# A change to a kernel

A Trainium2 kernel in Tile. Each change is traced through the code before it is run; then its result is given, and at the end why.

## The inputs

From the reference program:

~~~python
D_MODEL = 1024
BATCH = 1
SEQ = 512
DEPTH = 2
GRID_W = 64
CTX_LEN = 256
N_AB = (DEPTH + 1) // 2
N_C = DEPTH // 2
A_HEADS = 8
A_KV_HEADS = 2
A_HEAD_DIM = 64
A_WIDTH = A_HEADS * A_HEAD_DIM
A_KV_WIDTH = A_KV_HEADS * A_HEAD_DIM
WINDOW = 128
Q_BLOCK = WINDOW
ROPE_BASE = 10000.0
B_WIDTH = D_MODEL // 2
CONV_W = 3
AB_IN_WIDTH = 2 * A_WIDTH + 2 * A_KV_WIDTH + 4 * B_WIDTH
AB_OUT_WIDTH = A_WIDTH + B_WIDTH
C_HEADS = 8
C_KEY_DIM = 128
C_VAL_DIM = D_MODEL // C_HEADS
C_F_WIDTH = C_HEADS * C_KEY_DIM
C_I_WIDTH = C_HEADS * C_VAL_DIM
C_IN_WIDTH = 3 * C_F_WIDTH + 2 * C_I_WIDTH
CHUNK = 32
DEEPNORM_ALPHA = (2 * DEPTH) ** 0.25
DEEPNORM_BETA = (8 * DEPTH) ** -0.25
LN_EPS = 1e-5
RMS_EPS = 1e-6
HEAD_DIM = 64
N_ATTN_HEADS = 8
N_KV_GROUPS = 2
GQA_RATIO = N_ATTN_HEADS // N_KV_GROUPS
ATTN_WIDTH = N_ATTN_HEADS * HEAD_DIM
N_MLP_GROUPS = 8
MLP_WIDTH = N_MLP_GROUPS * HEAD_DIM
MIX_WIDTH = ATTN_WIDTH + MLP_WIDTH
KV_WIDTH = N_KV_GROUPS * HEAD_DIM
N_BRANCH = 3
def setup_inputs(seed=0):
    out = dict(first_inputs(seed))
    for name, value in second_inputs(seed + 1).items():
        if name != "x":
            out[name + "_2"] = value
    return out
def setup_inputs(seed=0):
    import zlib
    import numpy as np
    out = dict(_drawn_inputs(seed))
    spreads = {}
    factors = {'ctx': 4.593,
     'sink_ab': 64.0,
     'gnorm_c': 8.0,
     'cmp_b1_2': 3.194,
     'gmlp_ln_g_2': 4.847,
     'gmlp_ln_b_2': 24.143,
     'conv_b_2': 2.672,
     'ple_norm_g_2': 7.341,
     'cmp_b2_2': 2.941}
    for name, (base, spread) in spreads.items():
        noise = np.random.default_rng([zlib.crc32(name.encode()), seed]).standard_normal(out[name].shape)
        drawn = base * np.exp(spread * noise) if base else spread * noise
        out[name] = __import__('jax').numpy.asarray(drawn.astype(out[name].dtype))
    for name, factor in factors.items():
        out[name] = (out[name] * factor).astype(out[name].dtype)
    return out
~~~

## The kernel

This version passes the check below. Parts that the changes do not touch are left out, as marked.

~~~python
import math
from contextlib import ExitStack
import numpy as np
import concourse.bass as bass
import concourse.tile as tile
from concourse import mybir
from concourse._compat import with_exitstack
F32 = mybir.dt.float32
F32R = mybir.dt.float32r
BF16 = mybir.dt.bfloat16
U8 = mybir.dt.uint8
AF = mybir.ActivationFunctionType
# ... lines 13 to 80 left out
def _pack(a):
# ... lines 82 to 100 left out
    for j in range(4):
        for b in (2304, 1280, 1792, 2816):
            cols.append(b + 128 * j + ar(128))
# ... lines 104 to 108 left out
    for h in range(8):
        for b in (1024, 2048, 0, 4096):
            cols.append(b + 128 * h + ar(128))
# ... lines 112 to 141 left out
    c.append(np.stack([_cols(a["c"][0]), _cols(a["c_ctx"])], 2).reshape(128, 16))
# ... lines 143 to 148 left out
    c.append(sk)
# ... lines 150 to 157 left out
class _Slots:
    def __init__(self, fill=()):
        self.fill, self.sides, self.debt = iter(fill), [], 0.0
    def side(self, steps):
        if next(steps, self) is not self:
            self.sides.append(steps)
# ... lines 164 to 169 left out
class _K:
    BANKS = {"mm": 2, "s": 3, "pt": 2, "o": 1}
# ... lines 172 to 181 left out
    def bk(self, tag, shape, name=None):
        return self.ps.tile(shape, F32, name=name or tag, tag=tag, bufs=self.BANKS[tag])
    def big(self, shape=(128, 512)):
        self.nbig += 1
        return self.bk(("mm", "mm", "s", "s", "s")[self.nbig % 5], list(shape), "bg")
# ... lines 187 to 213 left out
    def mm3(self, ps, w, x, k0=0, nk=8, first=True, last=True, c=128):
        for _ in self.mm3_steps(ps, w, x, range(k0, k0 + nk), first, last, c, k0):
# ... lines 216 to 293 left out
    def ada(self, b, tmp, tag="ada_sb", bufs=2):
# ... lines 295 to 306 left out
        pt = self.bk("pt", [128, 2, 128], "adat")
        for i in range(2):
            nc.tensor.transpose(pt[:, i, :], sb[:, 128 * i:128 * i + 128], self.ident)
        sums = tmp.tile([128, 2, 2], F32, name="ada_s", tag="ada_s", bufs=2)
        nc.vector.tensor_reduce(sums, pt.rearrange("p i (g j) -> p i j g", g=4)[:, :, 0:2, :], axis=AX.X, op=ALU.add)
# ... lines 312 to 319 left out
        to = self.h[:, 0:2, :].rearrange("p a b -> p (a b)")
# ... lines 321 to 344 left out
    def layer_norm(self, r, l, tmp, done):
        for _ in self.layer_norm_steps(r, l, tmp, done):
            pass
    def layer_norm_steps(self, r, l, tmp, done, total=None, bank="o", tag="nq"):
        nc = self.nc
        W = 256
# ... lines 351 to 355 left out
        mu = self.bk(bank, [128, W], "mu")
# ... lines 357 to 365 left out
        rs = self.rstd(sq, W, self.mean1k, LN_EPS / ALPHA ** 2, tmp, bank)
# ... lines 367 to 371 left out
    def sumsq(self, piece, W, tmp, tag="nq", fold=None):
        s = []
        for i in range(4):
            s.append(tmp.tile([128, 2, W], F32, name="nq", tag=tag, bufs=4))
# ... lines 376 to 384 left out
    def ab(self, sx, sc):
# ... lines 386 to 388 left out
        with ExitStack() as s1, ExitStack() as s2:
# ... lines 390 to 396 left out
            with ExitStack() as s3:
                dense = self.ab_dense(s3, hx, hc, qst, qc, kst, vt, sga, ob)
                next(dense)
                late = self.pool(s3, "ab_l")
                with self.tc.manual_schedule(engines={mybir.EngineType.PE}):
                    self.ab_units(late, qst, qc, kst, vt, sga, _Slots(dense))
# ... lines 403 to 418 left out
            latents = self.project8_steps(d["wo_ab"], self.operand(cx), [slice(0, S)], out, banks=["pt", "mm", "s", "s", "mm", "s", "s", "s"])
# ... lines 420 to 423 left out
            for _ in latents:
# ... lines 425 to 431 left out
    def ab_units(self, at, qst, qc, kst, vt, sga, slot):
        blocks = [(qc, n, S, []) for n in range(2)]
        for n in range(4):
            blocks.append((qst, n, 0, [(n + e, {-1: 1, 0: None, 1: 0}[e]) for e in (-1, 0, 1) if 0 <= n + e < 4]))
        units = [(blk, rp) for blk in blocks for rp in range(2)]
        last = None
        for unit in units + [None]:
# ... lines 439 to 444 left out
            if last:
                (_, n0, t0_, lb0), rp0, P = last
                keys = [4, 5] + [b for b, _ in lb0]
# ... lines 448 to 468 left out
    def turned(self, at, P, kk):
        nc = self.nc
        out = []
        for kb in kk:
            pt = self.bk("pt", [128, 512])
            for g in range(2):
                for i in range(2):
                    c = (2 * g + i) * 128
                    nc.tensor.transpose(pt[:, c:c + 128], P[g][:, i, kb * 128:(kb + 1) * 128], self.ident)
            out.append(at.tile([128, 512], F32, name="ptS", tag="ptS", bufs=3))
            self.nc.scalar.copy(out[-1], pt)
# ... lines 480 to 491 left out
    def ab_dense(self, st, hx, hc, qst, qc, kst, vt, sga, ob):
# ... lines 493 to 497 left out
        pss = [self.big() for _ in range(3)]
        psc = [self.big((128, 256)) for _ in range(2)] + [self.bk("pt", [128, 256])]
# ... lines 500 to 525 left out
        def proj(m):
            if m < 3:
                return ((pss[m], slice(0, S)), (psc[m], slice(S, T)))
            if m >= 9:
                for b in [b for _, b in zip(range(1), more)]:
                    self.ada_rest(b, at)
            if m < 6:
                w = self.wsplit(d["w_ab"][m])
                p, pc = self.big(), self.bk("pt", [128, 256])
            else:
                w = next(wq)
                p, pc = self.bk("mm", [128, S]), self.bk("mm", [128, 256])
# ... lines 538 to 560 left out
        for a, b in ((0, 4), (4, 6)):
            pv = self.bk("pt", [128, 4, 128])
# ... lines 563 to 602 left out
    def ab_unit(self, at, q, kst, rp, lb):
        nc = self.nc
        nb = len(lb)
        W = 256 + 128 * nb
        nr = 3 if nb else 2
        P = []
        for g in range(2):
# ... lines 610 to 617 left out
            if nb:
                parts.append((1, 256, lb[0][0] * 128, 128 * nb, [(i, m) for i, (_, m) in enumerate(lb) if m is not None],
# ... lines 620 to 651 left out
            P.append(p_)
# ... lines 653 to 655 left out
    def project8(self, *args):
        for _ in self.project8_steps(*args):
            pass
    def project8_steps(self, src, x, passes, evac, after=None, banks=None):
        for pi, sl in enumerate(passes):
# ... lines 661 to 676 left out
    def c_ctx(self, hc, norm):
        nc, d = self.nc, self.d
        xc = [lambda k, t=t: t[:, k, :] for t in hc]
        with ExitStack() as s2:
# ... lines 681 to 687 left out
            for h in range(8):
                pst = self.bk("s", [128, 2, 128])
                for dr in range(2):
                    next(steps, None)
                    next(steps, None)
                    p = self.bk("mm", [128, L])
# ... lines 694 to 708 left out
                    pt = self.bk("pt", [128, 2, 128])
                    for t in range(2):
                        nc.tensor.transpose(pt[:, t, :], kk[:, 128 * t:128 * t + 128], self.ident)
                    ks = tp.tile([128, 2, 128], F32, name="ks", tag="ks", bufs=3)
                    nc.scalar.copy(ks, pt)
# ... lines 714 to 717 left out
    def token_major(self, src, nn, xf, ts, bank, evac):
        nc = self.nc
        for n in range(nn):
            pss = [bank() for _ in ts]
# ... lines 722 to 731 left out
    def c_main(self, hx):
# ... lines 733 to 735 left out
        with ExitStack() as s2:
# ... lines 737 to 744 left out
            def proj(m):
                p = self.bk("mm", [128, S])
                self.mm3(p, self.wsplit(d["w_c"][m]), xx)
                return p
            for _ in self.head_in(0, tp, proj):
# ... lines 750 to 760 left out
    def head_in(self, h, tp, proj):
# ... lines 762 to 782 left out
        self.heads.append([KK, QQ, ff, kd, q])
        yield
    def head_gate(self, h, tp, proj):
# ... lines 786 to 789 left out
        self.heads[0].append(g)
# ... lines 791 to 827 left out
    def head_out(self, h, tp, iv):
# ... lines 829 to 833 left out
        for dr in range(2):
            pt = self.bk("pt", [128, 4, 128])
            for c in range(4):
                nc.tensor.transpose(pt[:, c, :], KK[:, dr, 128 * c:128 * c + 128], self.ident)
            kts.append(tp.tile([128, 4, 128], F32, name="kt", tag="kt", bufs=2))
            nc.scalar.copy(kts[dr], pt)
            nc.gpsimd.tensor_copy(st_[dr][:, 3 * dr, :], self.sctx[:, dr, h, :])
        for dr in range(2):
            order = [0, 1, 2, 3] if dr == 0 else [3, 2, 1, 0]
            pk = self.bk("pt", [128, 4, 128])
# ... lines 844 to 860 left out
        pt = self.bk("pt", [128, 4, 128])
        for c in range(4):
            nc.tensor.transpose(pt[:, c, :], on[:, c, :], self.ident)
        nc.vector.tensor_mul(self.oy[:, h, :], pt.rearrange("p a b -> p (a b)"), g)
    def c_out(self, cp):
# ... lines 866 to 868 left out
        for sl in HALVES:
# ... lines 870 to 872 left out
        kw = [[self.te.tile([128, 1024], F32R, name="kw", tag=t, bufs=b) for _ in range(2)]
              for t, b in (("kqc", 3), ("kq", 2), ("ff", 2))]
        for hf, sl in enumerate(HALVES):
            bank = ("o", "pt")[hf]
            total = cp.tile([128, 256], F32, name="total", tag="total", bufs=2)
            order = range(8)
            if hf:
                order = [*kept, *(m for m in range(8) if m not in kept)]
            for i, m in enumerate(order):
                w = (kept.pop(m) if m in kept else self.wsplit(self.d["wo_c"][m])) if hf or not 3 <= m < 6 else None
# ... lines 883 to 896 left out
            steps = self.layer_norm_steps(r, 1, cp, lambda k, xn: None, [total], bank, "lq")
# ... lines 898 to 902 left out
            self.norm_out(nrm, "pre_mix", 0, sl, sq, bank)
    def norm_in(self, *args):
        now(self.norm_in_steps(*args))
    def norm_in_steps(self, tmp, gain, l, sl):
# ... lines 907 to 909 left out
        for _ in range(4):
# ... lines 911 to 913 left out
    def norm_out(self, tmp, gain, l, sl, sq, bank="o", dst=None):
        pr = self.rstd(sq, sl.stop - sl.start, self.mean1k, NORM_EPS, tmp, bank)
        self.normed(tmp, pr, lambda k: self.h[:, k, sl], lambda k: self.c(gain, 8 * l + k), range(8), sl, dst)
    def scaled_in(self, gain, l, sl, dst=None, ks=range(8)):
# ... lines 918 to 929 left out
    def normed(self, tmp, pr, src, g, ks, sl, dst=None):
# ... lines 931 to 967 left out
    def group(self, srcs, banks, more=None, slot=None):
        pss = [self.bk(b, [128, S]) for _, b in zip(srcs, banks)]
        wq = self.wqueue([*srcs, *srcs])
        for sl in HALVES:
            x = [lambda k, t=t: t[:, k, sl] for t in self.a]
            for p in pss:
                for k, _ in enumerate(self.mm3_steps(p[:, sl], next(wq), x)):
# ... lines 975 to 979 left out
    def mixer(self, l, at):
# ... lines 981 to 995 left out
        with ExitStack() as sl_, ExitStack() as sg:
# ... lines 997 to 1016 left out
            if True:
                for hf in self.nsa(lp, qst, kst, kcst, vv, vcz, gt, cmask, slot):
                    slot.side(self.mix_norm(l, "attn_g", self.ao, 0, hf, True, 4 if hf else 2))
# ... lines 1020 to 1038 left out
                self.up = self.group([wu[i] for i in range(self.GROUP)], ("mm", "mm", "s", "s", "s", "pt", "pt"), slot=slot)
                assert not slot.sides
# ... lines 1041 to 1043 left out
    def mix_norm(self, l, gain, src, k0, hf, quick=False, wait=2):
        nc, tmp = self.nc, self.nrm
        sq = [tmp.tile([128, 2, 256], F32, name="msq", tag="nq", bufs=4) for _ in range(2)]
# ... lines 1047 to 1050 left out
        for _ in range(wait):
            yield
        pr = yield from self.rstd_steps([sq[0][:, 0, :]], 256, self.mean512, NORM_EPS * (1 if quick else 4), tmp, "pt")
        g = lambda k: self.c(gain, 4 * l + k - k0)
        if quick:
            return self.normed(tmp, pr, lambda k: src[:, k - k0, :], g, range(k0, k0 + 4), HALVES[hf])
        pr_ = tmp.tile([128, 256], F32, name="pr", tag="nt", bufs=4)
        nc.scalar.copy(pr_, pr)
        for k in range(k0, k0 + 4):
            t = tmp.tile([128, 256], F32, name="nt", tag="nt", bufs=4)
            nc.gpsimd.tensor_mul(t, src[:, k - k0, :], pr_)
            hi, lo = (x[:, k, HALVES[hf]] for x in self.a)
# ... lines 1063 to 1065 left out
    def mixer_in(self, l, at, gp, u, qst, kst, kcst, vv, vcz, gt):
# ... lines 1067 to 1071 left out
        ptt = lambda n, s: self.bk("pt", s, n)
# ... lines 1073 to 1095 left out
        with self.tc.issue_after(self.hold) if l else ExitStack():
            nc.vector.tensor_mul(ws, ws, tri[:, None, :].to_broadcast([128, 8, 128]))
        v = gp.tile([128, 4, S], F32, name="v")
        def proj(m, bank=self.big):
            p = bank()
# ... lines 1101 to 1127 left out
        zv = lambda ts, bank: self.token_major(d[f"w_zv{l}"], 1, lambda k, b, t: self.a[b][:, k, 128 * t:128 * t + 128], ts,
                                               bank, gln_evac)
        zv((0, 1), lambda: self.bk("mm", [128, 512]))
# ... lines 1131 to 1133 left out
        pg = self.bk("pt", [128, S])[0:24, :]
        gr = dict(zip(order, self.group([wi[m] for m in order], ("s", "s", "s", "mm", "mm"), (pg, wgs))))
# ... lines 1136 to 1171 left out
        def spatial(i, hf):
            p = self.bk("mm", [128, 2, 2, 128])
            for j in range(2):
                for c in range(2):
                    for e in range(2):
                        g = 4 * i + 2 * j + e
                        nc.tensor.matmul(p[64 * e:64 * e + 64, j, c, :], v[:, 2 * hf + c, 64 * g:64 * g + 64], ws[:, g, :],
# ... lines 1179 to 1181 left out
            x = u[:, 2 * i:2 * i + 2, HALVES[hf]].rearrange("p j (c t) -> p j c t", c=2)
            nc.gpsimd.tensor_mul(x, x, t)
            return 1200
        def rest(wq, slot):
            def ublock(j):
                p = self.bk("mm", [128, S])
# ... lines 1188 to 1191 left out
            pss = [self.bk("mm", [128, S]) for _ in range(2)]
# ... lines 1193 to 1205 left out
            for hf in range(2):
                for i in range(2):
                    yield spatial(i, hf)
                slot.side(self.mix_norm(l, "mlp_g", u[:, :, HALVES[hf]], 4, hf))
        yield rest
        pv = []
        for b in range(2):
            pv.append(proj(12 + b, lambda: self.bk("s", [128, S])))
# ... lines 1214 to 1216 left out
        vs = [ev("v_") for _ in range(2)]
# ... lines 1218 to 1250 left out
    def mixer_out(self, l, at):
# ... lines 1252 to 1257 left out
        def half(wq, sl):
            for m in range(8):
                p = self.bk(("mm", "mm", "s")[m % 3], [128, 256])
                yield from self.mm3_steps(p, next(wq), [lambda k, t=t: t[:, k, sl] for t in self.a], (4, 5, 6, 7, 0, 1, 2, 3))
                evac(m, sl, p)
        def after(sl):
# ... lines 1264 to 1268 left out
            for _ in range(12):
# ... lines 1270 to 1345 left out
    def nsa_turned(self, at, pc):
        nc = self.nc
        ptc = at.tile([128, 2, 128], F32, name="ptc", tag="ptc", bufs=1)
        pt = self.bk("pt", [128, 2, 128])
        for g in range(2):
            nc.tensor.transpose(pt[:, g, :], pc[:, 4 * g:4 * g + 4, :].rearrange("p a b -> p (a b)"), self.ident)
        nc.scalar.copy(ptc, pt)
        return ptc
    def nsa_scores(self, at, n, rp, b, qst, kst, gt):
        nc = self.nc
        q0 = 128 * n
        W = 128 * (n + 1)
        sm = at.tile([128, 2, 2], F32, name="sm", tag="sm", bufs=4)
        P = []
        for g in range(2):
# ... lines 1361 to 1373 left out
            P.append(p_)
# ... lines 1375 to 1393 left out
    def ffn_main(self, l, hp, fp):
        nc, d = self.nc, self.d
        ax = [lambda k, t=t: t[:, k, :] for t in self.a]
        fh = [hp.tile([128, NF, S], F32R, name=f"fh{i}") for i in range(2)]
        ev = lambda n: fp.tile([128, S], F32, name=n, tag="ev", bufs=4)
        def conv(m, p):
            t = ev("cv")
            cw = lambda i: self.c("conv_w", (3 * l + i) * 44 + m)
            nc.scalar.activation(t, p, AF.Identity, bias=self.c("conv_b", 44 * l + m), scale=cw(2))
            for i, s in ((1, 1), (0, 2)):
                nc.vector.scalar_tensor_tensor(t[:, s:], p[:, :S - s], cw(i), t[:, s:], op0=ALU.mult, op1=ALU.add)
            return t
        pend = []
        def done(m, p):
            q = self.nrm.tile([128, S], F32, name="q", tag="nq", bufs=4)
            nc.vector.tensor_mul(q, p, self.rr)
            pend.append(conv(m, q))
            if m % 2:
                a, b = pend
                pend.clear()
                nc.scalar.activation(a, a, AF.Silu)
                nc.gpsimd.tensor_mul(a, a, b)
                self.split(fh[0][:, m // 2, :], fh[1][:, m // 2, :], a)
        wu = d[f"wup{l}"]
        for m, p in enumerate(self.up):
            done(m, p)
        for m in range(self.GROUP, 2 * NF):
            p = self.big()
            self.mm3(p, self.wsplit(wu[m]), ax)
            done(m, p)
        fg = self.ap.tile([128, 8, S], F32, name="ffg", tag="a0", bufs=1)
        acc = self.nrm.tile([128, S], F32, name="acc", tag="acc", bufs=1)
        evac = self.post_evac(self.nrm, fg, acc, "post_ffn", l)
        pl = [[None] * 2, [None] * 2]
        for k in range(2):
            t = self.wload(d["pT"][l, k])
            for j in range(2):
                pl[j][k] = fp.tile([128, S], F32R, name="pl", tag="ev", bufs=4)
            self.split(pl[0][k], pl[1][k], t)
        wd = d[f"wdn{l}"]
        cuts = ((0, 8), (8, 15), (15, 22))
        wq = self.wqueue([wd[m, :, 128 * a:128 * b] for m in range(8) for a, b in cuts])
        with self.tc.manual_schedule(engines={mybir.EngineType.PE}):
            for m in range(8):
                p = self.bk("mm", [128, S])
                for a, b in cuts:
                    self.mm3(p, next(wq), [lambda k, t=t: t[:, k, :] for t in fh], a, b - a, a == 0, b == NF)
                evac(m, slice(0, S), p)
        return fg, acc, pl
    def ple(self, l, fp, fg, acc, pl):
        nc, d = self.nc, self.d
        if l == 0:
            pa = [self.ap.tile([128, 2, 8, 256], F32R, name="paA", tag="a1", bufs=1), fp.tile([128, 2, 8, 256], F32R, name="paB")]
            part = lambda j, hf: pa[hf][:, j, :, :]
        else:
            pa = [self.ap.tile([128, 8, S], F32R, name="paA", tag="a1", bufs=1), fp.tile([128, 8, S], F32R, name="paB")]
            part = lambda j, hf: pa[j][:, :, HALVES[hf]]
        rr = fp.tile([128, S], F32, name="rrp")
        pp = fp.tile([128, 8, S], F32, name="pp")
        wp = [self.wsplit(d[f"wpp{l}"][k]) for k in range(2)]
        wg = d[f"wpg{l}"]
        keep = lambda: [fp.tile([128, 1024], F32R, name="kw", tag="kw", bufs=10) for _ in range(2)]
        ws = {0: self.wsplit(wg[0])}
        ws.update((m, self.wsplit(wg[m], *keep())) for m in (1, 2))
        def added():
            for _ in range(2):
                yield
            pr = yield from self.rstd_steps([acc], S, self.mean1k, NORM_EPS, self.nrm)
            with self.tc.manual_schedule(engines={mybir.EngineType.DVE}):
                lows = []
                for hf, sl in enumerate(HALVES):
                    for i in range(4):
                        v, h = fg[:, 2 * i:2 * i + 2, sl], self.h[:, 2 * i:2 * i + 2, sl]
                        nc.vector.tensor_mul(v, v, pr[:, None, sl].to_broadcast([128, 2, 256]))
                        nc.vector.tensor_add(h, h, v)
                        for args in lows:
                            nc.vector.scalar_tensor_tensor(*args, op0=ALU.mult, op1=ALU.subtract)
                        lows = []
                        for k in (2 * i, 2 * i + 1):
                            x, g = self.h[:, k, sl], self.c("ple_norm", 8 * l + k)
                            hi, lo = (part(j, hf)[:, k, :] for j in range(2))
                            nc.scalar.activation(hi, x, AF.Copy, scale=g)
# ... lines 1476 to 1491 stand in the diff
        def projected():
            for m in range(8):
                p = self.bk(("mm", "s", "pt")[m % 3], [128, S])
                for i, (k, a, b) in enumerate([(k, a, b) for k in range(2) for a, b in ((0, 0), (0, 1), (1, 0))]):
                    nc.tensor.matmul(p, wp[k][a][:, 128 * m:128 * m + 128], pl[b][k], start=i == 0, stop=i == 5)
                nc.scalar.copy(pp[:, m, :], p)
                yield 1361
        def gate(m, sl, p):
            t = fp.tile([128, S], F32, name="gt", tag="gt", bufs=2)[:, :sl.stop - sl.start]
            nc.vector.tensor_mul(t, p, rr[:, sl])
            nc.scalar.activation(t, t, AF.Tanh, scale=0.5)
            nc.vector.scalar_tensor_tensor(t, t, 1.0, pp[:, m, sl], op0=ALU.add, op1=ALU.mult)
            nc.vector.scalar_tensor_tensor(self.h[:, m, sl], t, 0.5, self.h[:, m, sl], op0=ALU.mult, op1=ALU.add)
            if l == 1:
                nc.sync.dma_start(self.out[m, :, sl], self.h[:, m, sl])
        def half(p, w, hf, **kw):
            return self.mm3_steps(p, w, [lambda k, j=j: part(j, hf)[:, k, :] for j in range(2)], **kw)
        def gates():
            first = range(3)
            ps = [self.bk(b, [128, S]) for b in ("mm", "mm", "s")]
            for hf, sl in enumerate(HALVES):
                for i in range(4):
                    for m in first:
                        for w in half(ps[m][:, sl], [t[:, 256 * i:] for t in ws[m]], hf, ks=(2 * i, 2 * i + 1), first=i == 0,
                                      last=i == 3, k0=2 * i):
                            yield w
# ... lines 1518 to 1524 stand in the diff
                    yield from self.mm3_steps(p, ws[m], [lambda k, x=x: x[:, k, :] for x in pa])
                    gate(m, slice(0, S), p)
# ... lines 1527 to 1533 stand in the diff
                    self.new_a()
                    slot.side(self.norm_in_steps(self.nrm, "pre_mix", 1, sl))
        def all_of(*its):
            for x in its:
                yield from x
        slot = _Slots(all_of(projected(), gates()))
        with self.tc.manual_schedule(engines={mybir.EngineType.PE}):
            slot.side(added())
            while True:
                slot(1400)
                if slot.debt == 0.0:
                    break
            assert not slot.sides
        if l == 0:
            self.norm_in(self.nrm, "pre_mix", 1, HALVES[1])
        self.tap(f"he{l}", self.h)
    def program(self, st):
        self.begin(st)
        with ExitStack() as sx:
            with ExitStack() as s1:
                with ExitStack() as s2:
                    hx, hc, norm = self.ab(sx, s2)
                    self.sctx = self.pool(s1, "sctx").tile([128, 2, 8, 128], F32, name="sctx")
                    self.c_ctx(hc, norm)
                self.te = self.pool(sx, "ce", side="right")
                self.oy = self.pool(sx, "oy", side="right").tile([128, 8, S], F32, name="oy")
                self.c_main(hx)
                self.tap("oy", self.oy)
            self.ap = self.pool(st, "b2a")
            self.nrm = self.pool(st, "b2t")
            self.new_a()
            with ExitStack() as s1:
                self.c_out(self.pool(s1, "co"))
        self.tap("h0", self.h)
        self.block2(st)
@with_exitstack
def kernel_body(ctx: ExitStack, tc: tile.TileContext, d: dict, out: bass.AP):
    _K(tc, d, out).program(ctx)
def kernel(**inputs):
    import concourse.bacc as _bacc
    from concourse.bass_utils import run_bass_kernel_spmd as _run
    arrays = _pack(inputs)
    nc = _bacc.Bacc("TRN2", target_bir_lowering=False, num_devices=1)
    d = {n: nc.dram_tensor(f"in_{n}", a.shape, mybir.dt.from_np(a.dtype), kind="ExternalInput").ap()
         for n, a in arrays.items()}
    out = nc.dram_tensor("out_h", [8, 128, S], F32, kind="ExternalOutput").ap()
    with tile.TileContext(nc, schedule_with_timeline_sim=True) as tc:
        kernel_body(tc, d, out)
    r = _run(nc, [{f"in_{n}": a for n, a in arrays.items()}], core_ids=[0])
    h = r.results[0]["out_h"]
    return np.ascontiguousarray(h.reshape(D, S).T)[None]
~~~

## The check

Each version is built for the chip and then run in the instruction-level simulator with its race detector on. The run must end, and the outputs must be finite and agree with the reference within bounds. A version can fail by a data race, a semaphore race, a deadlock, NaN or inf, wrong values, a read of memory that it has not written, or a refusal by the build. The simulator fills memory that was never written with NaN and refuses most reads of bytes that still belong to an earlier tile. Tile gives a tile its slot at its first write; tiles of one tag take their slots in the order in which the code first writes them, while other ready work may be reordered; a deadlock over slots is found when the kernel is built. The race detector takes semaphore waits and drains, with what follows from them, as order. Queue order serves between TensorE's matmuls and transposes, except in the row-tile case below; on another engine it does not order a compute instruction's write after an earlier compute instruction's read, whatever the distance. It also counts as data races, when nothing orders them, two engines on one PSUM bank and 32-partition quadrant, reads included; two matmuls from different row tiles of one tiling mode into one bank and quadrant; and two Pool instructions in which different Q7 cores both read or both write the same 16 partitions, the cores being counted from each operand's start partition. A wait on an engine's compute instruction covers its earlier compute instructions. Most reads of SBUF or PSUM bytes last written under another tensor's name are refused, padding included.

## Change 1, to the kernel above

~~~diff
--- before.py
+++ after.py
@@ -1476,16 +1476,16 @@
                             lows.append((lo, x, g, hi))
                 for args in lows:
                     end = nc.vector.scalar_tensor_tensor(*args, op0=ALU.mult, op1=ALU.subtract)
-            self.hold = end.ins
-            with self.tc.issue_after(self.hold):
                 sqs = []
                 for n, sl in enumerate(HALVES):
                     ws[3 + n] = self.wsplit(wg[3 + n], *keep())
                     sqs.append(self.sumsq(lambda i, t: nc.scalar.activation(t, self.h[:, 2 * i:2 * i + 2, sl], AF.Square), 256,
                                           fp if n else self.nrm, "sq" if n else "nq", fold=nc.vector))
+            self.hold = end.ins
+            with self.tc.issue_after(self.hold):
                 ws[5] = self.wsplit(wg[5], *keep())
             for n, sl in enumerate(HALVES):
-                for _ in range(1 if n else 15):
+                for _ in range(1 if n else 18):
                     yield
                 nc.scalar.copy(rr[:, sl], (yield from self.rstd_steps(sqs[n], 256, self.mean1k, NORM_EPS, self.nrm)))
             self.tap(f"hf{l}", self.h)
@@ -1518,7 +1518,7 @@
             for m in first:
                 gate(m, slice(0, S), ps[m])
             ws.update((m, self.wsplit(wg[m])) for m in (6, 7))
-            bank = lambda m: ("s", "s", "mm", "mm", "s")[m - 3]
+            bank = lambda m, late=False: ("s", "s", *(("mm", "mm", "s") if l or late else ("pt", "pt", "mm")))[m - 3]
             if l:
                 for m in range(3, 8):
                     p = self.bk(bank(m), [128, S])
@@ -1527,7 +1527,7 @@
                 return
             for hf, sl in enumerate(HALVES):
                 for m in range(3, 8):
-                    p = self.bk(bank(m), [128, 256])
+                    p = self.bk(bank(m, hf), [128, 256])
                     yield from half(p, ws[m], hf)
                     gate(m, sl, p)
                 if hf == 0:
~~~

### Trace

1. The diff, in order.
 - Hunk 1a: the `sqs` loop (`wsplit` of `wg[3]`, `wg[4]`, two `sumsq` calls) leaves `issue_after(self.hold)` and enters the DVE `manual_schedule` block. Tags on the printed lines: `kw`, `nq`, `sq`.
 - Hunk 1b: `self.hold = end.ins` comes after that loop; only the `ws[5]` split stays behind it.
 - Hunk 1c: the first wait goes from 15 yields to 18, so `rr` is written later.
 - Hunk 2: `bank` gains `late`. For l = 0 and hf = 0, m = 5, 6, 7 use `pt`, `pt`, `mm`; otherwise `mm`, `mm`, `s`.
 - Hunk 3: the call passes `hf` as `late`.

2. Do the `kw` slots still suffice? `ws.update((m, self.wsplit(wg[m], *keep())) for m in (1, 2))` takes 4 tiles, m = 3, 4 take 4 and m = 5 takes 2. That is 10 tiles against `bufs=10`. None waits for a release, so a fixed DVE order cannot stall on this tag.

3. Can the fixed DVE order form a cycle? The block multiplies `fg`, adds into `h`, issues the delayed subtractions, drains the last `lows`, and then reaches the sums.
 - `sumsq` takes squares of `h` on ScalarE and folds them with `fold=nc.vector`. The squares need the `h` additions, which stand earlier in the same DVE order.
 - `sumsq` makes 4 tiles per call; `nq` and `sq` get 4 each, and `nq` has `bufs=4`. Earlier `nq` holders include FFN `q` tiles, whose printed readers come before this block.
 - The body of `wsplit` is left out. Its printed inputs are DRAM weights and its outputs fresh `kw` tiles, so nothing printed makes it wait on a later DVE instruction.

4. Is `end` still the intended instruction? The last trip of `for args in lows` binds it, and the moved code does not rebind it. `issue_after` adds only a same-engine edge from `ws[5]` work to an earlier instruction. The layer-1 use, `with self.tc.issue_after(self.hold) if l`, also points backwards. No cycle follows.

5. Does anything lose its data order by leaving `issue_after`? That block adds NoSync edges only. The squares read `h` after its writes in trace order, so Tile's tracked dependency supplies the semaphore.

6. Could `gate` read `rr` before it is traced? `gate(m, slice(0, S), ps[m])` reads both halves, and no printed assertion guards it.
 - `projected` yields 8 × 1361 = 10888, about 7.8 calls of 1400.
 - `gates` then makes 2 × 4 × 3 = 24 `half` calls of 2 k each. Scaling 1361 for six 512-column matmuls gives about 340 per k, so 48 × 340 = 16320 and the first gate falls near call 19 or 20. A fixed per-matmul cost would move it to 20 or 21.
 - `added` has 2 yields, then `rstd_steps`, 18 yields, `rstd_steps`, 1 yield, `rstd_steps`. One yield is consumed by `side` itself. With no inner yields the second `rr` copy falls at call 21; with 15 it fell at 18.
 - The bodies of `_Slots.__call__`, `mm3_steps` and `rstd_steps` are left out, so the yield values and side order are unknown. The estimate puts the two close together without proving an early read; this place stays open.

7. Do the sides finish? `assert not slot.sides` follows the loop. After the first gates, layer 0 still runs 2 × 5 × 24 matmuls of 256 columns and layer 1 runs 5 × 24 of 512, each about 27 µs or 19 calls. Three later calls fit.

8. Do the new banks have slots? At hf = 0, `ps` holds two `mm` and one `s`. m = 3, 4 take the other two `s` slots, and m = 5, 6 take the two `pt` slots, last used by `projected` m = 2, 5 and emptied by `nc.scalar.copy(pp[:, m, :], p)`. m = 7 takes `mm` once `ps[0]` has been read by its gate. That gate depends on `rr`, whose statistics matmuls must precede it in PE order; under step 6's normal order they do. At hf = 1 the tags are the old ones.

9. Is `bank(m, hf)` in range and legal? The tuple has 5 entries for m - 3 = 0..4. A `[128,256]` fp32 tile is 1024 bytes, inside a 2 KiB bank. Each accumulation has a tile of its own. As the Trainium skill states, `first_mm` clears the bank on the written quadrants; no other open group shares that bank. VectorE reads one PSUM tensor in `gate`, which is legal.

10. Weighing: slots, DVE order and banks close on printed lines. The riskiest access is the first `gate` read of `rr` after the longer wait; the line supplying its data is `nc.scalar.copy(rr[:, sl], ...)`, and its placement hangs on unprinted step counts. No failure follows certainly, so a pass is forecast, with an early read of unwritten `rr` as the main alternative.

Verdict before the run: it passes the check (chance of passing: 66 in 100).

### Result

The version read memory that it had not written, or went out of bounds.

~~~text
RuntimeError: Attempt to read data for sbuf tensor rrp_14414 (id: 1818) accessed memory that's potentially conflicting with
  - fh0_12180 (line 1397, id: 1528)
~~~

## Trying a fix

Step 6 left this place open: `gate(m, slice(0, S), ps[m])` is traced before both `rr` copies. `rrp_14414` is `rr`, still unwritten there, so its bytes still count as `fh0_12180` (line 1397). Waiting 18 yields instead of 15 set it off; 15 yields bring the copies ahead again.

~~~diff
--- before.py
+++ after.py
@@ -1486,5 +1486,5 @@
                 ws[5] = self.wsplit(wg[5], *keep())
             for n, sl in enumerate(HALVES):
-                for _ in range(1 if n else 18):
+                for _ in range(1 if n else 15):
                     yield
                 nc.scalar.copy(rr[:, sl], (yield from self.rstd_steps(sqs[n], 256, self.mean1k, NORM_EPS, self.nrm)))
~~~

With 15 yields the copies into `rr` stand where they stood in the passing kernel, because the moved `sqs` loop has no yield and the bank choice comes after the first gates. Left to prove are the fixed DVE order around `wsplit` and `sumsq`, whose bodies are partly hidden, and the `pt` slots for m = 5 and 6. Both have only earlier work to wait for on the printed lines, so a pass is likely. Chance of passing: 88 in 100.

The patched version passed the check.

The run confirms that the wait of 15 closes the reported fault, with the moved `sqs` loop and the new banks kept; the patched version was not run on a chip. It cures the fault and gives up the longer wait, while the order still rests on a count: the printed `gate` has no guard. That the gate was traced before both `rr` copies is not established: at least one copy came too late, and the report does not say which.

## Why change 1 failed

The deciding rule is the check's refusal of bytes last written under another tensor's name. The first gates read `slice(0, S)`, so one half of `rr` still unwritten is enough, and Tile cannot record a dependency on a write that is not yet traced. Before the change only the wait of 15 kept the copies ahead.

A chip would compute wrong values as well: `gate` multiplies by leftover bytes, and what it makes of the product is added into `self.h`. The failing version was not run there.

The trace in hindsight. Step 6 found the place and then left it open, and step 10 turned that into a pass. Its own figures pointed to failure: 10888 + 16320 = 27208, and 27208 / 1400 = 19.4, so the first gate falls in call 20, while the second copy falls in call 21 (18 with the old 15). Any yield inside `rstd_steps` makes the copy later still. These costs are estimates, but the printed `gate` has no guard tying it to the copies, and the diff widens exactly that wait.

Step 8 rests on "under step 6's normal order they do", which was never established for the failing version. The patched version passed with the new banks in place, so they were not a second fault once the wait was back at 15. Step 7 counted whether `added` finishes, not whether it finishes before its reader.

To carry over. When a change alters the yield count of a generator that writes a tile read by another interleaved generator, compare the estimated call of the last write with that of the first read. A margin of about one call on the wrong side, with nothing enforcing the order, is a failure to forecast.
